# Multi-layer block with feed-forward, attention, recurrent, convolution and state-space mixers

A Trainium2 kernel in Tile, and a series of changes to it. Each change is traced through the code, then its result is given.

Activations lie as 128-partition tiles of 256 tokens. Weights stream from HBM in chunks of eight 128x128 blocks and are split into a high and a low F32R part, and `blockmul` sums three products per block into a one-bank PSUM tile. The `Weights` class loads and splits ahead of use, while `Fill`, `steps`, `late` and `Slots` interleave side work with the main projections. Tiles come from pools whose tags have fixed slot counts, such as six `mm` banks, and a tile gets its slot at its first write. Semaphores and data order come from tracked tile accesses, and `chained` shifts the scheduling priority.

## The inputs

The reference program's inputs, by name, type and shape:

~~~text
x: float32 [1, 256, 1024]
ffn1_w_gate: float32 [2, 1024, 2816]
ffn1_w_up: float32 [2, 1024, 2816]
ffn1_w_down: float32 [2, 2816, 1024]
ffn2_w_gate: float32 [2, 1024, 2816]
ffn2_w_up: float32 [2, 1024, 2816]
ffn2_w_down: float32 [2, 2816, 1024]
norm_pre: float32 [2, 3, 1024]
norm_post: float32 [2, 3, 1024]
ab_w_in: float32 [1, 1024, 2560]
ab_w_out: float32 [1, 1024, 1024]
lru_conv_w: float32 [1, 4, 512]
lru_conv_b: float32 [1, 512]
lru_gate_a_w: float32 [1, 8, 64, 64]
lru_gate_a_b: float32 [1, 8, 64]
lru_gate_x_w: float32 [1, 8, 64, 64]
lru_gate_x_b: float32 [1, 8, 64]
lru_lambda: float32 [1, 512]
c_w_in: float32 [1, 1024, 3072]
c_conv_w: float32 [1, 3, 1024]
c_w_out: float32 [1, 1024, 1024]
c_2: float32 [1, 1024]
ctx_2: float32 [1, 256, 1024]
c_ctx_2: float32 [1024]
ada_w_2: float32 [1, 1024, 9216]
ada_b_2: float32 [1, 9216]
ffn1_norm_pre_2: float32 [1, 1024]
ffn1_norm_post_2: float32 [1, 1024]
ffn1_w_gate_2: float32 [1, 1024, 2816]
ffn1_w_up_2: float32 [1, 1024, 2816]
ffn1_w_down_2: float32 [1, 2816, 1024]
mix_norm_pre_2: float32 [1, 1024]
mix_norm_post_2: float32 [1, 1024]
w_in_2: float32 [1, 1024, 2840]
fourier_w_2: float32 [1, 4, 64, 64]
conv_w_2: float32 [1, 3, 1792]
conv_b_2: float32 [1, 1792]
dt_bias_2: float32 [1, 2, 12]
a_log_2: float32 [1, 2, 12]
d_skip_2: float32 [1, 12]
ssd_norm_2: float32 [1, 768]
w_out_2: float32 [1, 1024, 1024]
ffn2_norm_pre_2: float32 [1, 1024]
ffn2_norm_post_2: float32 [1, 1024]
ffn2_w_gate_2: float32 [1, 1024, 2816]
ffn2_w_up_2: float32 [1, 1024, 2816]
ffn2_w_down_2: float32 [1, 2816, 1024]
~~~

## The kernel

This version passes the check below. Parts that the changes do not touch are left out, as marked.

~~~python
import math
from collections import deque
from contextlib import ExitStack
import numpy as np
import concourse.bass as bass
import concourse.tile as tile
from concourse import mybir
from concourse._compat import with_exitstack
F32 = mybir.dt.float32
F32R = mybir.dt.float32r
I32 = mybir.dt.int32
AF = mybir.ActivationFunctionType
ALU = mybir.AluOpType
PSUM = bass.MemoryType.PSUM
IN_ORDER = mybir.DependencyInfo(mybir.DependencyClass.NoSync, mybir.DependencyReason.DATA)
L = 256
ND = 8
NF = 22
NR = 44
EPS = 1e-6
CH = 8
GRP_X = [int(x) for x in '11,11'.split(",")]
GRP_C = [4, 4, 4, 4, 3, 3]
NW = 5
VEC = [
# ... lines 26 to 30 left out
VOFF = {}
# ... lines 32 to 35 left out
NVEC = _o
CST = [("ident", 128)]
CA = [("cos", 256), ("sin", 256), ("perm", 128), ("causal", 128), ("ga", 512), ("gx", 512)]
CB = [("cl", 512), ("sl", 512), ("cd", 256), ("fw", 256), ("mask", 384), ("group", 6)]
# ... lines 40 to 45 left out
CST_O, NCST = offsets(CST)
CA_O, NCA = offsets(CA)
CB_O, NCB = offsets(CB)
PH = 2048
NX = L + 2
# ... lines 51 to 56 left out
def whole(name, n):
    return [(name, c) for c in range(n)]
WIN = ["dt", "u0", "u1", "b0", "c0", "x0", "x1", "b1", "c1", "x2", "x3", "b2", "c2", "x4", "x5", "b3", "c3",
       "z0", "z1", "z2", "z3", "z4", "z5"]
AB = [("x", j) for j in range(4)] + [(k, j) for j in range(4) for k in "qk"] + [(k, j) for k in "gv" for j in range(4)]
MAIN = (ffn_order("f1_0_gu", "f1_0_dn", GRP_X) + whole("ab_in", 20) + whole("ab_out", 8)
# ... lines 63 to 67 left out
def block_kernel(ctx: ExitStack, tc: tile.TileContext, A: dict):
    nc = tc.nc
    RD = int('0')
    N3 = tuple(int(x) for x in '4,7,5'.split(","))
    FL = int('1')
    LEFT = int('40')
    A0 = int('12')
    MA = [int(x) for x in '32,32'.split(",")]
    MT = [int(x) for x in '168,150,60'.split(",")]
# ... lines 77 to 79 left out
    LT = int('0')
    WS = int('30')
    WT = int('5')
    SK = int('2')
    V, S, T, D = nc.vector, nc.scalar, nc.tensor, nc.sync
    pri = {'f': 50, 'g': 150, 'a': 150, 'm': 100}
    now = [""]
    def chained(c, fn):
        before, now[0] = now[0], c
        k = pri.get(c, 0) - pri.get(before, 0)
        tc.cur_priority += k
        fn()
        tc.cur_priority -= k
        now[0] = before
    def pool(name, space=None):
        kw = {} if space is None else {"space": space}
        return ctx.enter_context(tc.tile_pool(name=name, bufs=1, **kw))
    cp, mw, fw, ap, bp, sp = (pool(n) for n in ("consts", "mainw", "fillw", "acts", "bacts", "small"))
    ps = pool("psum", PSUM)
    def mk(p, tag, bufs):
        def alloc(name, dt=F32):
            return p.tile([128, L], dt, tag=tag, name=name, bufs=bufs)
        return alloc
    aH, aY, aT, aR = mk(ap, "H", int('24')), mk(ap, "Y", 8), mk(ap, "T", int('6')), mk(ap, "R", 2)
    bP, bH, bY, bT = mk(bp, "P", 16), mk(bp, "H", 10), mk(bp, "Y", 8), mk(bp, "T", int('5'))
    def pm(name="pm"):
        return ps.tile([128, 512], F32, tag="mm", name=name, bufs=6)
    def small(name, w, bufs=3):
        return sp.tile([128, w], F32, name=name, bufs=bufs)
    xall = cp.tile([128, ND, L], F32, name="xall")
    vec = cp.tile([128, NVEC], F32, name="vec")
    nc.scalar.dma_start(vec, A["vec"])
    cst = cp.tile([128, NCST], F32, name="cst")
    X = [xall[:, d, :] for d in range(ND)]
    ident = cst[:, 0:128]
    def vc(name, i=0, n=1):
        o, w = VOFF[name]
        return vec[:, o + i:o + i + n]
    ones = cp.tile([128, 128], F32, name="ones")
    V.memset(ones, 1.0)
    hpost = cp.tile([128, 48], F32, name="hpost")
    class Weights:
        def __init__(self, order, p, pre, nraw, nw, nwl=None):
            self.order, self.p, self.pre, self.nraw, self.nw, self.nwl = order, p, pre, nraw, nw, nwl or nw
            self.pos = {key: n for n, key in enumerate(order)}
# ... lines 125 to 127 left out
        def tile(self, tag, dt, bufs):
            return self.p.tile([128, CH * 128], dt, tag=tag, name=self.pre + tag, bufs=bufs)
# ... lines 130 to 132 left out
        def load_to(self, n):
            while self.nd < min(n, len(self.order)):
                name, i = self.order[self.nd]
                self.raws[self.nd] = self.tile("raw", F32, self.nraw)
# ... lines 137 to 142 left out
        def high_to(self, n):
            while self.nh < min(n, len(self.order)):
                self.load_to(self.nh + 1)
                wh = self.tile("wh", F32R, self.nw)
# ... lines 147 to 151 left out
        def split_to(self, n):
            while self.nl < min(n, len(self.order)):
                self.high_to(self.nl + 1)
                wh = self.tiles[self.nl][0]
                wl = self.tile("wl", F32R, self.nwl)
                raw = self.raws.pop(self.nl)
                for s in self.parts(self.nl):
                    chained(self.kind, lambda: V.tensor_tensor(wl[:, s], raw[:, s], wh.bitcast(F32)[:, s], ALU.subtract))
                self.tiles[self.nl] = wh, wl
                self.done[self.nl] = W.cur
                self.nl += 1
                self.load_to(self.nl + self.nraw)
        def ahead(self):
            self.split_to(min(self.cur + self.nwl, self.nh))
            late.turn()
            self.high_to(self.full + self.nw)
        def ready(self, n):
            return n < self.nl and W.cur >= self.done[n] + 2
        def trickle(self):
            if self.nl < self.nh:
                self.split_to(self.nl + 1)
            elif self.nd > self.nh and W.cur >= self.loaded[self.nh] + 4:
                self.high_to(min(self.nh + 1, self.full + self.nw))
        def blk(self, name, i, n=1, m=128):
            c, j = divmod(i, CH)
            k = self.pos[name, c]
            self.cur = max(self.cur, k)
            if k == self.cur:
                self.full = k + (j + n == CH)
            self.split_to(k + 1)
            s = slice(j * 128, j * 128 + (n - 1) * 128 + m)
            return self.tiles[k][0][:, s], self.tiles[k][1][:, s]
    class Late:
        def __init__(self):
            self.t, self.due = 0, []
# ... lines 187 to 190 left out
        def turn(self):
            self.t += 1
            now = [fn for d, fn in self.due if d <= self.t]
            self.due = [x for x in self.due if x[0] > self.t]
            for fn in now:
                fn()
        def drain(self):
            while self.due:
                self.turn()
    late = Late()
    W = Weights(MAIN, mw, "", *(int(x) for x in '4,5,5'.split(",")))
    def blockmul(out, w, x, start, stop):
        (wh, wl), (xh, xl) = w, x
        T.matmul(out, wh, xh, start=start, stop=False)
        T.matmul(out, wh, xl, start=False, stop=False)
        T.matmul(out, wl, xh, start=False, stop=stop)
    def proj(out, name, idx, src, m=128):
        for k, i in enumerate(idx):
            blockmul(out, W.blk(name, i, m=m), src[k], k == 0, k == len(idx) - 1)
    def split(src, alloc, name, lag=False):
        hi = alloc(name + "h", F32R)
        S.activation(hi, src, AF.Copy)
        lo = alloc(name + "l", F32R)
        def low():
            V.tensor_tensor(lo, src, hi.bitcast(F32), ALU.subtract)
        if lag:
            late.put(1, low)
        else:
            low()
        return hi, lo
    def square(src, alloc):
        t = alloc("sq")
        S.activation(t, src, AF.Square)
        return t
    def sums(tiles):
        p = pm("pss")
        for i, a in enumerate(tiles):
            for t in range(2):
                T.matmul(p[:, t:t + 1], a[:, t * 128:t * 128 + 128], ones[:, 0:1],
                         start=(i + t == 0), stop=(i == len(tiles) - 1), skip_group_check=True)
        return p
    def newton(p, w, pre, n=1024.0, eps=None):
        x, r, a = small(pre + "nx", w), small(pre + "nr", w), small(pre + "na", w)
        N = nc.gpsimd if pre in '0' else V
        def scale():
            if eps is None:
                V.tensor_scalar(x, p[:, :w], 1.0 / n, EPS, op0=ALU.mult, op1=ALU.add)
            else:
                V.scalar_tensor_tensor(x, p[:, :w], 1.0 / n, eps, op0=ALU.mult, op1=ALU.add)
        st = [scale,
              lambda: N.tensor_scalar(r.bitcast(I32), x.bitcast(I32), -0.5, float(0x5F200000), op0=ALU.mult, op1=ALU.add)]
        for f, c in ((-0.7039552, 1.68192691), (-0.49998596, 1.49998628)):
            st += [lambda: N.tensor_tensor(a, r, r, ALU.mult),
                   lambda f=f: N.scalar_tensor_tensor(a, a, f, x, op0=ALU.mult, op1=ALU.mult),
                   lambda c=c: N.scalar_tensor_tensor(r, a, c, r, op0=ALU.add, op1=ALU.mult)]
        return r, x, st
    def run(steps):
        for s in steps:
            s()
    def urgent(steps):
        for s in steps:
            chained("n", s)
    def spread(r, p, rows=128):
        for t in range(2):
            T.matmul(p[:, t * 128:t * 128 + 128], r[:, t:t + 1].to_broadcast([128, rows]), ident,
                     start=True, stop=True)
        return p[:, :L]
    class Fill:
        def __init__(self):
            self.items, self.todo, self.open, self.w = deque(), [], 0, None
        def tile(self, name):
            assert self.open < 2
            self.open += 1
            return ps.tile([128, 512], F32, tag="fl", name=name, bufs=2)
        def pe(self, n, *kinds, wait=False):
            done = 0
            while done < n and self.items and self.items[0][0] in kinds:
                _, key, fn, ok = self.items[0]
                if key is not None and RD and not self.w.ready(self.w.pos[key]) or not ok():
                    if not wait:
                        break
                    self.flush()
                    while not ok():
                        step()
                        late.turn()
                self.items.popleft()
                chained("f", fn)
                done += 1
            return done
# ... lines 280 to 289 left out
        def closed(self, n):
            self.open -= n
# ... lines 292 to 294 left out
        def add(self, kind, name, keys, block, done, ends=1, ok=lambda: True):
            st = {}
            for k, key in enumerate(keys):
                def item(k=k):
                    if k == 0:
                        st["p"] = self.tile(name)
                    block(st["p"], k)
                    if k == len(keys) - 1:
                        self.after(lambda: self.free(done, st["p"], ends))
                self.items.append((kind, key, item, (lambda: self.open < 2 and ok()) if k == 0 else lambda: True))
        def step(self, kind, fn, ok):
            self.items.append((kind, None, fn, ok))
    fill = Fill()
    steps = deque()
    def step(n=1):
        while n > 0 and steps:
            chained("s", steps.popleft())
            n -= 1
    mods = [cp.tile([128, 2, 24], F32, name=f"mod{g}") for g in range(3)]
    def ada_steps(units):
        chunks = [(u, b, nv) for u, nv in units for b in range(8)]
        raws, box, out = deque(), {}, []
        def load(u, b, nv):
            raw = fw.tile([128, 1024], F32, tag="araw", name="araw", bufs=2)
            D.dma_start(raw, A["ada"][u * 8 + b])
            raws.append(raw)
        def first():
            box["c"] = cp.tile([128, PH], F32, tag="phase", name="crep")
# ... lines 323 to 326 left out
        def dot(o, x, y, z):
            V.scalar_tensor_tensor(o, x, 1.0, y, op0=ALU.mult, op1=ALU.mult, accum_out=z)
        def second_vector(u, b):
# ... lines 330 to 332 left out
            for k, z in enumerate((mods[u // 3][:, 1, i:i + 1], box["half"][:, b:b + 1])):
                s = slice(k * 512, k * 512 + 512)
                dot(pm("pmod"), raws[0][:, s], c[:, 1024 + k * 512:1536 + k * 512], z)
        def first_vector(u, b, ahead):
            i, raw = u % 3 * 8 + b, raws.popleft()
            dot(raw, raw, box["c"][:, 0:1024], mods[u // 3][:, 0, i:i + 1])
# ... lines 339 to 353 left out
    cx = {"ys": [None] * ND}
    def ctx_act(g, u, alloc, hs):
        h = bT("ch")
        S.activation(h, g[:, :L], AF.Silu)
        V.tensor_tensor(h, u[:, :L], h, ALU.mult)
        hi = split(h, alloc, "ch", True)
        late.put(2, lambda: hs.append(hi))
    def accumulate(p, ys, d, alloc, name):
        if ys[d] is None:
            ys[d] = alloc(name)
# ... lines 364 to 367 left out
        def block(p, k, o):
            blockmul(p[:, :L], fill.w.blk("f1_2_gu", f * 16 + o + k), cx["hl"][k], k == 0, k == 7)
# ... lines 370 to 374 left out
        def block(p, k):
            blockmul(p[:, :L], fill.w.blk("f1_c_dn", b + k), hs[k], k == 0, k == n - 1)
# ... lines 377 to 387 left out
    def new_split(sh=None):
        xh = ap.tile([128, ND, NX], F32R, tag="xh", name="xh", bufs=1)
        xl = ap.tile([128, ND, NX], F32R, tag="xl", name="xl", bufs=1)
# ... lines 391 to 396 left out
        def __init__(self):
            self.ys, self.acc, self.last = [None] * ND, None, None
        def add(self, d, src):
            a, b = self.acc, self.last
            self.last = square(src, aT)
            if a is None:
                self.acc = b
            else:
                V.tensor_tensor(b, a, b, ALU.add)
                self.acc = b
    def scale_y(post, d, cc, pr):
        y = post.ys[d]
        V.scalar_tensor_tensor(y, y, cc[:, d:d + 1], pr, op0=ALU.mult, op1=ALU.mult)
# ... lines 410 to 423 left out
    def transition(lead, xs, gc, post=None, cc=None, w=None, n=N3, kinds="cd"):
# ... lines 425 to 434 left out
        def pair(i, n=1):
            V.tensor_tensor(sq[i], sq[i], sq[i + n], ALU.add)
# ... lines 437 to 452 left out
        run([lambda: pair(0), lambda: pair(2), lambda: low(0), lambda: pair(0, 2), lambda: pair(4), lambda: low(1),
             lambda: pair(6), lambda: pair(4, 2), lambda: pair(0, 4)])
        def lows(ks, ts):
            for k, t in [(k, t) for k in ks for t in ts]:
                p, (name, b, m) = tiles[t], lead[t]
# ... lines 458 to 468 left out
        return tail(xh, xl, nx, tiles, rn, ms)
    def start(lead, xh, xl, gc, tiles):
        sq = []
        def part(d):
# ... lines 473 to 505 left out
        return tail(xh, xl, L, tiles, rn, ms)
    def tail(xh, xl, nx, tiles, rn, ms):
        r = aR("rrow")
        S.activation(r, spread(rn, pm("prs")), AF.Copy)
# ... lines 510 to 513 left out
    def ffn_lead(gu):
        return [(gu, 8 * i, 128) for i in range(4)]
    def ffn(gu, dn, first, groups, post, nxt, shift=False, tick=None):
        xhl, lead, r = first[:3]
        nx = NX if shift else L
# ... lines 519 to 539 left out
        for gi, n in enumerate(groups):
# ... lines 541 to 581 left out
            b0 += n * ND
    def outproj(name, src, post, alloc, lead=None):
        for d in range(ND):
            if lead and d < len(lead):
# ... lines 586 to 594 left out
            S.activation(post.ys[d], p[:, :L], AF.Copy)
    def softplus(out, u, alloc):
        t = {}
        def s0():
# ... lines 599 to 610 left out
        def s3(i):
            V.scalar_tensor_tensor(t["q"], t["q"], 1.0 / i, t["z2"], op0=ALU.add, op1=ALU.mult)
# ... lines 613 to 618 left out
        def __init__(self):
            self.t, self.due = 0, {}
        def later(self, n, fn):
            self.due.setdefault(self.t + n, []).append(lambda c=now[0]: chained(c, fn))
# ... lines 623 to 630 left out
    def load_phase(name, n):
        phase[name] = cp.tile([128, PH], F32, tag="phase", name=name)
        D.dma_start(phase[name][:, :n], A[name])
    def c(name, i=0, w=None):
        o, ww = CA_O[name]
        return phase["ca"][:, o + i:o + i + (w or ww)]
    sp4, nsp4 = cp.tile([128, 4], F32, name="sp4"), cp.tile([128, 4], F32, name="nsp4")
    hb = cp.tile([128, 8], F32, name="hb")
    identr = cp.tile([128, 128], F32R, name="identr")
    causalr = cp.tile([128, 128], F32R, name="causalr")
# ... lines 641 to 648 left out
    def mix_ab(first, post, nxt):
# ... lines 650 to 659 left out
        def conv0(j):
            us[j].append(aH("xc"))
            S.activation(us[j][1], us[j][0], AF.Identity, bias=vc("lru_conv_b", j), scale=vc("lru_conv_w", 12 + j))
# ... lines 663 to 692 left out
        def gelu():
            for j in range(4):
                S.activation(gs[j], gs[j], AF.Gelu_apprx_tanh)
        def rotate(key):
            q = qk[key]
            p = pm("prt")
# ... lines 699 to 703 left out
        def scores(h):
# ... lines 705 to 709 left out
            for t in range(2):
                n, o = 128 * (t + 1), 128 * t
                T.matmul(p[:, o:o + n], q[hp, o:o + 128], k[hp, :n], start=True, stop=False, skip_group_check=True)
                T.matmul(p[:, o + n - 128:o + n], identr, causalr, start=False, stop=True, skip_group_check=True)
            for t in range(2):
                n, o = 128 * (t + 1), 128 * t
                V.tensor_reduce(mx[:, t:t + 1], p[:, o:o + n], mybir.AxisListType.X, ALU.max, negate=True)
                e.append(aT("e"))
                S.activation(e[t][:, :n], p[:, o:o + n], AF.Exp, bias=mx[:, t:t + 1], accum_out=mx[:, 2 + t:3 + t])
            def scale():
                V.reciprocal(mx[:, 2:4], mx[:, 2:4])
                for t in range(2):
                    n = 128 * (t + 1)
                    V.tensor_scalar(e[t][:, :n], e[t][:, :n], mx[:, 2 + t:3 + t], None, op0=ALU.mult)
            slots.later(1, scale)
            slots.later(2, lambda: transpose(h, e))
        def transpose(h, e):
            p = pm("ppt")
            T.transpose(p[:, 0:128], e[0][:, 0:128], ident)
            T.transpose(p[:, 128:256], e[1][:, 0:128], ident)
            T.transpose(p[:, 256:384], e[1][:, 128:256], ident)
            if h % 2 == 0:
                et["half"] = bH("et")
            a, b = bY("et"), et["half"][:, 128 * (h % 2):128 * (h % 2) + 128]
            S.activation(a, p[:, 0:256], AF.Copy)
            S.activation(b, p[:, 256:384], AF.Copy)
            et[h] = a, b
        def attend(h):
            j, hp, vs = h // 2, slice(64 * (h % 2), 64 * (h % 2) + 64), slice((h % 4) * 64, (h % 4) * 64 + 64)
            if h % 2 == 0:
                src[4 + j] = pm("pat")
            p = src[4 + j]
            T.matmul(p[hp, :L], vv[0][h // 4][:, vs], et[h][0], start=True, stop=False, skip_group_check=True)
            T.matmul(p[hp, 128:L], vv[1][h // 4][:, vs], et[h][1], start=False, stop=True,
                     skip_group_check=True)
            if h % 2:
                src[4 + j] = split(p[:, :L], aY, "o", True)
        V.tensor_scalar(r8, r, 0.125, None, op0=ALU.mult)
        for j in range(4):
            W.high_to(w0 + 3 + j)
            us[j] = [aH("lx")]
            V.tensor_tensor(us[j][0], lead[j][:, :L], r, ALU.mult)
            if j % 2:
                W.split_to(w0 + 2 + j)
        fill.flush()
        for j, s in enumerate((0, 3, 6, 9)):
# ... lines 756 to 767 left out
        for i, (kind, j) in enumerate(AB[4:]):
# ... lines 769 to 791 left out
            if i == 15:
                for t in range(2):
                    v0, v1 = aH("v0"), aH("v1")
                    S.activation(v0, pv[t][:, :256], AF.Copy, scale=rn[:, t:t + 1])
                    S.activation(v1, pv[t][:, 256:], AF.Copy, scale=rn[:, t:t + 1])
                    vv.append((v0, v1))
            fill.flush()
# ... lines 799 to 804 left out
        for h in range(8):
            attend(h)
            if h % 2:
                src[h // 2] = split(gs[h // 2], aH, "g", True)
        late.drain()
        tiles = lead_out("ab_out", src, 0, 8)
        fill.flush()
        outproj("ab_out", src, post, aH, tiles)
    def lead_out(name, src, k0, k1, tiles=None):
        tiles = tiles or [pm("po") for _ in range(4)]
        for k in range(k0, k1):
            for d, p in enumerate(tiles):
                blockmul(p[:, :L], W.blk(name, d * 8 + k), src[k], k == 0, k == 7)
        return tiles
    def mix_c(first, post, nxt, tick):
        xhl, lead, r = first[:3]
        w0 = W.cur
        rs2 = aR("rs2")
        V.tensor_tensor(rs2, r, r, ALU.mult)
        src = []
        def gated(pc, pt, j):
            m, o = aT("m"), aT("o")
            S.activation(m, pt[:, :L], AF.Copy)
            V.tensor_tensor(m, pc[:, :L], m, ALU.mult)
            V.tensor_tensor(m, m, rs2, ALU.mult)
            S.activation(o, m, AF.Copy, scale=vc("c_conv_w", 16 + j))
            return m, o
        def conv(pb, m, o, j):
            for s in (1, 2):
                V.scalar_tensor_tensor(o[:, s:], m[:, :L - s], vc("c_conv_w", (2 - s) * 8 + j), o[:, s:],
                                       op0=ALU.mult, op1=ALU.add)
            V.tensor_tensor(o, pb[:, :L], o, ALU.mult)
            src.append(split(o, aH, "o"))
        def tile_of(i):
            if i < 4:
                return lead[i]
            p = pm("pc")
            proj(p[:, :L], "c_in", [i * 8 + k for k in range(8)], xhl)
            W.ahead()
            tick()
            return p
        for j in range(8):
            pc, pt = tile_of(3 * j), tile_of(3 * j + 1)
            m, o = gated(pc, pt, j)
            if j == 0:
                W.split_to(w0 + 3)
            pb = tile_of(3 * j + 2)
            conv(pb, m, o, j)
            if j == 0:
                W.split_to(w0 + 4)
                fill.flush()
        nxt()
        outproj("c_out", src, post, aH)
    def modcols(g, w, gpre, name):
        m = mods[g]
        gs = cp.tile([128, 8], F32, name="gs" + name)
        V.scalar_tensor_tensor(gs, m[:, w, 8:16], 1.0, vc(gpre, 0, 8), op0=ALU.add, op1=ALU.mult)
        return gs, m[:, w, 0:8]
    def gatecols(g, w, gpost, half, name):
        cc = cp.tile([128, 8], F32, name="cc" + name)
# ... lines 865 to 875 left out
        def add(i):
            V.tensor_tensor(sq[2 * i], sq[2 * i], sq[2 * i + 1], ALU.add)
            if i % 2:
                V.tensor_tensor(sq[2 * i - 2], sq[2 * i - 2], sq[2 * i], ALU.add)
            if i == 3:
                V.tensor_tensor(sq[0], sq[0], sq[4], ALU.add)
# ... lines 882 to 889 left out
        def rep():
            box["r"] = spread(box["n"], pm("prs"))
# ... lines 892 to 895 left out
        def low(d, t, s):
            V.scalar_tensor_tensor(out[d][1], t, s, out[d][0].bitcast(F32), op0=ALU.add, op1=ALU.subtract)
# ... lines 898 to 921 left out
        def add(d):
            y = cx["ys"][d]
            V.scalar_tensor_tensor(y, y, cx["cc"][:, d:d + 1], box["r"], op0=ALU.mult, op1=ALU.mult)
            V.tensor_tensor(cx["x2"][d], cx["x2"][d], y, ALU.add)
        return ([load] + factor_steps(lambda: cx["ys"], box) + [lambda d=d: add(d) for d in range(ND)]
                + ctx_norm_steps(lambda: cx["x2"], lambda: cx["g2"], lambda: cx["s2"]))
    aneg = cp.tile([64, 1], F32, name="aneg")
    def dt_steps(box, alloc):
        def a(name):
            return alloc(name)[:NR, :]
        def rest():
# ... lines 933 to 935 left out
            box["tot"] = sp.tile([NR, 1], F32, name="tot", bufs=2)
# ... lines 937 to 939 left out
    def conv0(o, src, j):
        S.activation(o, src, AF.Identity, bias=vc("conv_b", j), scale=vc("conv_w", 14 + j))
    def conv1(o, raw, j):
        V.scalar_tensor_tensor(o[:, 1:], raw[:, :L - 1], vc("conv_w", j), o[:, 1:], op0=ALU.mult, op1=ALU.add)
        V.scalar_tensor_tensor(o[:, :L - 1], raw[:, 1:], vc("conv_w", 28 + j), o[:, :L - 1],
                               op0=ALU.mult, op1=ALU.add)
    wn, bn, xw, h0, ctx_b, ctx_x = [], {}, {}, {}, {}, {}
    def ctx_mixer_items():
        def tile_item(name, i, m, done):
            def block(p, k):
                blockmul(p[:m, :L], fill.w.blk("win_c", i * 8 + k, m=m), cx["hl"][k], k == 0, k == 7)
            fill.add("w", name, [("win_c", i)] * 8, block, done)
        def dt_done(p):
            box = {"u": bH("dtu")[:NR, :]}
            S.activation(box["u"], p[:NR, :L], AF.Identity, bias=vc("dtb")[:NR])
            def weights0():
                cs, da, tot = box["cs"], box["da"], box["tot"]
                cx["wd"] = wd = bH("wd")[:NR, :]
                V.memset(wd, 0.0)
                S.activation(wd[0:12], cs[0:12], AF.Exp, scale=-1.0, bias=tot[0:12])
                V.tensor_tensor(cs[32:44], cs[32:44], da[32:44], ALU.subtract)
                S.activation(wd[32:44], cs[32:44], AF.Exp)
            def weights1():
                wd, dt = cx["wd"], box["dt"]
                V.tensor_tensor(wd[0:12], wd[0:12], dt[0:12], ALU.mult)
                V.tensor_tensor(wd[32:44], wd[32:44], dt[32:44], ALU.mult)
            def turn():
                p = pm("pwn")
                for t in range(2):
                    T.transpose(p[:, t * 64:t * 64 + NR], cx["wd"][:, t * 128:t * 128 + 128], ident[:NR, :NR])
                w = sp.tile([128, 128], F32, name="wn", bufs=1)
                for t in range(2):
                    V.tensor_copy(w[:, 64 * t:64 * t + NR], p[:, 64 * t:64 * t + NR])
                late.put(2, lambda: wn.extend([w[:, :64], w[:, 64:]]))
            steps.extend(dt_steps(box, bH) + [weights0, weights1, lambda: None, turn])
        def conv_done(store, i, j):
            def done(p):
                raw, o = bT("cvr"), bT("cx")
                S.activation(raw, p[:, :L], AF.Copy)
                conv0(o, p[:, :L], j)
                late.put(1, lambda: conv1(o, raw, j))
                late.put(2, lambda: S.activation(o, o, AF.Silu, scale=2.0))
                late.put(3, lambda: store.update({i: o}))
            return done
        def b_turn(j):
            def fn():
                p = pm("pbn")
                for t in range(2):
                    T.transpose(p[:, t * 128:t * 128 + 128], ctx_b[j][:, t * 128:t * 128 + 128], ident)
                bn[j] = bH("bn")
                S.activation(bn[j], p[:, :256], AF.Copy)
            fill.step("w", fn, lambda: j in ctx_b)
        def x_turn(jj):
            def fn():
                for t in range(2):
                    p = pm("pxn")
                    for i in range(2):
                        T.transpose(p[:, i * 128:i * 128 + 128], ctx_x[2 * jj + i][:, t * 128:t * 128 + 128], ident)
                    for dr in range(2):
                        xw[t, dr, jj] = w = (bH if jj == 2 else bY)("xw")
                        per_head(w, p, wn[t], dr, jj)
            fill.step("w", fn, lambda: len(wn) == 2 and 2 * jj + 1 in ctx_x)
        def state(g):
            def fn():
                for dr in range(2):
                    p = pm("ph0")
                    h = 3 * g
                    while h < 3 * g + 3:
                        n = min(3 * g + 3, (h // 4 + 1) * 4) - h
                        o, c = (h - 3 * g) * 64, (h % 4) * 64
                        for t in range(2):
                            T.matmul(p[:, o:o + n * 64], bn[g][:, t * 128:t * 128 + 128],
                                     xw[t, dr, h // 4][:, c:c + n * 64], start=(t == 0), stop=(t == 1))
                        h += n
                    h0[g, dr] = bP("h0")
                    S.activation(h0[g, dr][:, :192], p[:, :192], AF.Copy)
            fill.step("s", fn, lambda: True)
        tile_item("pdtc", 0, NR, dt_done)
        for j in range(4):
            tile_item("pwc", 1 + j, 128, conv_done(ctx_b, j, 10 + j))
            if j:
                b_turn(j - 1)
# ... lines 1022 to 1028 left out
        for g in range(4):
            state(g)
    def per_head(w, p, cols, dr, jj):
        wcol = cols[:, 32 * dr + 4 * jj:32 * dr + 4 * jj + 4]
        V.tensor_tensor(w.rearrange("p (h e) -> p h e", h=4), p[:, :256].rearrange("p (h e) -> p h e", h=4),
                        wcol[:, :, None].to_broadcast([128, 4, 64]), ALU.mult)
# ... lines 1035 to 1040 left out
    def mix_ssd(first, post, nxt):
# ... lines 1042 to 1044 left out
        def c(name, i=0, w=None):
            o, ww = CB_O[name]
            return phase["cb"][:, o + i:o + i + (w or ww)]
        slots = Slots()
        T_, box = {}, {}
        xd, cbm, yt, src, f1 = {}, {}, [None] * 6, [], {}
        rows = {}
        def take(name, p):
            kind, j = name[0], int(name[1]) if name[1].isdigit() else 0
            m = NR if kind == "d" else 128
            s, t = small("sw", 1, 6), (aH if kind in "du" else aT)("wr")
            S.activation(s[:m], p[:m, L:L + 1], AF.Copy)
            V.tensor_tensor(t[:m], p[:m, :L], r[:m], ALU.mult)
            if kind == "d":
                box["u"] = t[:NR]
                def bias():
                    V.tensor_tensor(s[:NR], s[:NR], vc("dtb")[:NR], ALU.add)
                    V.tensor_scalar(t[:NR], t[:NR], s[:NR], None, op0=ALU.add)
                steps.extend([bias] + dt_steps(box, aH) + [decays, turned, spread_out])
            elif kind == "u":
                T_[name] = t
                slots.later(2, lambda: S.activation(t, t, AF.Identity, bias=s))
            elif kind == "z":
                T_[name] = z = aY("z")
                slots.later(1, lambda: V.tensor_scalar(z, t, s, 0.5, op0=ALU.add, op1=ALU.mult))
                slots.later(2, lambda: S.activation(t, z, AF.Tanh))
                slots.later(3, lambda: V.scalar_tensor_tensor(z, t, 1.0, z, op0=ALU.add, op1=ALU.mult))
            else:
                jj, o, th = {"c": 0, "x": 4, "b": 10}[kind] + j, aH(name), bT("th")
                def centre():
                    S.activation(t, t, AF.Identity, bias=s)
                    conv0(o, t, jj)
                def store():
                    V.scalar_tensor_tensor(o, th, 1.0, o, op0=ALU.add, op1=ALU.mult)
                    T_[name] = o
                slots.later(2, centre)
                slots.later(3, lambda: conv1(o, t, jj))
                slots.later(4, lambda: S.activation(th, o, AF.Tanh))
                slots.later(5, store)
        def decays():
            rows["AT"] = AT = aR("AT")[:NR, :]
            V.memset(AT, 0.0)
            V.tensor_copy(AT[0:12], box["cs"][0:12])
            V.tensor_tensor(AT[32:44], box["da"][32:44], box["cs"][32:44], ALU.subtract)
            hi, lo = aH("ATh", F32R)[:NR, :], aH("ATl", F32R)[:NR, :]
            S.activation(hi, AT, AF.Copy)
            V.tensor_tensor(lo, AT, hi.bitcast(F32), ALU.subtract)
            rows["AT2"] = hi, lo
            rows["dg"] = dg = sp.tile([NR, NR], F32, name="dg", bufs=1)
            V.tensor_scalar(dg, ident[:NR, :NR], box["tot"], None, op0=ALU.mult)
        def turned():
            p = pm("pnat")
            for t in range(2):
                for i, sr in enumerate((rows["AT"], box["dt"])):
                    T.transpose(p[:, 128 * t + 64 * i:128 * t + 64 * i + NR], sr[:, t * 128:t * 128 + 128], ident[:NR, :NR])
            T.matmul(p[:, 256:256 + NR], ones[:NR, :], rows["dg"], start=True, stop=True)
            rows["p"] = p
        def spread_out():
            p = rows["p"]
            w = sp.tile([128, 320], F32, name="nat", bufs=1)
            for i in range(5):
                V.tensor_copy(w[:, 64 * i:64 * i + NR], p[:, 64 * i:64 * i + NR])
            rows["nA"] = w[:, 0:64], w[:, 128:192]
            rows["dn"] = w[:, 64:128], w[:, 192:256]
            rows["tot"] = w[:, 256:320]
        def x_turn(jj):
            for t in range(2):
                p = pm("pxn")
                for i in range(2):
                    T.transpose(p[:, i * 128:i * 128 + 128], T_[f"x{2 * jj + i}"][:, t * 128:t * 128 + 128], ident)
                for dr in range(2):
                    xd[t, dr, jj] = w = (bH if jj == 2 else bP)("xd")
                    per_head(w, p, rows["dn"][t], dr, jj)
        def masked(g):
            for t in range(2):
                p = pm("pcb")
                T.matmul(p[:, :L], T_[f"b{g}"][:, t * 128:t * 128 + 128], T_[f"c{g}"], start=True, stop=True)
                for dr in range(2):
                    cbm[g, t, dr] = m = bY("cbm")
                    if t == dr:
                        V.tensor_tensor(m, p[:, :L], c("mask", 128 * dr, 256), ALU.mult)
                    else:
                        mask = c("mask", 256 * dr, 128)
                        V.tensor_tensor(m[:, :128], p[:, 128 * t:128 * t + 128], mask, ALU.mult)
        def head(h):
            g = h // 3
            ar = pm("par")
            big = fw.tile([128, 1024], F32, tag=("raw", "araw", "wh", "wl")[h % 4], name="seg", bufs=2)
            es = []
            for dr in range(2):
                i = 32 * dr + h
                for k in range(2):
                    T.matmul(ar[:, 256 * dr:256 * dr + 256], identr[:NR, i:i + 1].to_broadcast([NR, 128]),
                             rows["AT2"][k], start=(k == 0), stop=(k == 1))
            for dr in range(2):
                i = 32 * dr + h
                e, o = big[:, 256 * dr:256 * dr + 256], big[:, 512 + 128 * dr:640 + 128 * dr]
                S.activation(e, ar[:, 256 * dr:256 * dr + 256], AF.Relu, bias=rows["nA"][dr][:, i:i + 1], scale=-1.0)
                t = 1 - dr
                S.activation(o, ar[:, 256 * dr + 128 * t:256 * dr + 128 * t + 128], AF.Relu,
                             bias=rows["nA"][t][:, i:i + 1], scale=-1.0)
                es += [(e, 0, 256, dr, dr), (o, 128 * t, 128, t, dr)]
            def exps():
                S.activation(big[:, 0:768], big[:, 0:768], AF.Exp, scale=-1.0)
                for dr in range(2):
                    i = 32 * dr + h
                    eo = (aT, bT)[dr]("eo")
                    S.activation(eo, ar[:, 256 * dr:256 * dr + 256], AF.Exp, bias=rows["tot"][:, i:i + 1] if dr else 0.0)
                    es.append((eo, 0, L, None, dr))
            def mults():
                for e, lo, n, t, dr in es:
                    V.tensor_tensor(e, e, T_[f"c{g}"] if t is None else cbm[g, t, dr][:, :n], ALU.mult)
            slots.later(1, exps)
            slots.later(2, mults)
            slots.later(3, lambda: combine(h, es))
        def combine(h, es):
            j, hp = h // 2, slice(64 * (h % 2), 64 * (h % 2) + 64)
            if h % 2 == 0:
                yt[j] = fill.tile("py")
# ... lines 1164 to 1173 left out
            if h % 2:
                yt[j] = y = aH("yt")
                V.scalar_tensor_tensor(y, T_[f"x{j}"], vc("d_skip", j), p[:, :L], op0=ALU.mult, op1=ALU.add)
                fill.open -= 1
        def fourier1():
            for j in range(2):
                for t in range(2):
                    p = pm("pf1")
                    T.matmul(p[:, :256], T_[f"u{j}"][:, t * 128:t * 128 + 128], c("cd"), start=True, stop=True)
                    f1[j, t] = bH("f1")
                    S.activation(f1[j, t], p[:, :256], AF.Copy)
        def fourier2():
            for j in range(2):
                p = pm("pf2")
                for t in range(2):
                    T.matmul(p[:, :L], f1[j, t][:, :128], c("cl", t * 256, 256), start=(t == 0), stop=False)
                    T.matmul(p[:, :L], f1[j, t][:, 128:], c("sl", t * 256, 256), start=False, stop=(t == 1))
                f1[j] = f1[j, 0]
                S.activation(f1[j], p[:, :L], AF.Copy)
        def fourier3():
            for j in range(2):
                p = pm("pf3")
                T.matmul(p[:, :L], c("fw", j * 128, 128), f1[j], start=True, stop=True)
                src.append(split(p[:, :L], aH, "fo"))
        def gate(j):
            V.tensor_tensor(yt[j], yt[j], T_[f"z{j}"], ALU.mult)
            rows[j] = square(yt[j], aY)
        def group_sums(b):
            p = pm("pgn")
            for j in range(3):
                for t in range(2):
                    T.matmul(p[:, 2 * t:2 * t + 2], rows[3 * b + j][:, t * 128:t * 128 + 128], c("group", 2 * j, 2),
                             start=(j + t == 0), stop=(j == 2), skip_group_check=True)
            rows["g"], _, st = newton(p, 4, "g", 192.0)
            run(st)
        def group_scale(b):
            r4 = rows["g"]
            for j in range(3):
                p = pm("pgr")
                if j == 1:
                    spread(r4[:, 0::2], p[:64], 64)
                    spread(r4[:, 1::2], p[64:], 64)
                else:
                    spread(r4[:, j // 2::2], p)
                jj = 3 * b + j
                V.scalar_tensor_tensor(yt[jj], yt[jj], vc("ssd_norm", jj), p[:, :L], op0=ALU.mult, op1=ALU.mult)
                src.append(split(yt[jj], aH, "ys"))
        plan = {}
        def at(s, fn, c):
            plan.setdefault(s, []).append(lambda: chained(c, fn))
        at(3, fourier1, "o")
        at(5, fourier2, "o")
        at(7, fourier3, "o")
        for jj, s in ((0, 7), (1, 11), (2, 15)):
            at(s, lambda jj=jj: x_turn(jj), "x")
        for g, s in ((0, 6), (1, 9), (2, 13), (3, 16)):
            at(s, lambda g=g: masked(g), "k")
        for h in range(12):
            at(6 + h, lambda h=h: head(h), "h")
        for j in range(6):
            at(max(11 + 2 * j, 16 + j), lambda j=j: gate(j), "h")
        at(19, lambda: group_sums(0), "h")
        last = len(WIN) - 4
        def slot(s):
            step(4)
            slots.next()
            for fn in plan.get(s, []):
                fn()
# ... lines 1242 to 1244 left out
        take("u1", lead[2])
        W.split_to(w0 + 3)
        take("b0", lead[3])
        W.high_to(w0 + 5)
        fill.flush()
        for s in range(last):
            i = s + 4
            p = pm("pw")
            proj(p[:, :NX], "win_x", [i * 8 + k for k in range(8)], xhl)
            W.ahead()
            chained("t", lambda: take(WIN[i], p))
            fill.pe(3 if s < 5 else 1000, "w", "s", wait=s >= 5)
# ... lines 1257 to 1269 left out
    def npre(l, i):
        return vc("norm_pre", (l * 3 + i) * 8, 8)
    def npost(l, i):
        o = (l * 3 + i) * 8
        return vc("norm_post", o, 8) if i == 1 else hpost[:, o:o + 8]
    def ticks(total, n, kind, mods_n=0, skip=SK):
        st = {"n": 0, "done": 0, "ada": 0}
        def fn():
            st["n"] += 1
            step(1)
            while ada and st["ada"] < mods_n * st["n"] // n:
                st["ada"] += 1
                chained("a", ada.popleft())
            if skip < st["n"] <= n:
                st["done"] += fill.pe(total * (st["n"] - skip) // (n - skip) - st["done"], *kind)
            fill.flush()
# ... lines 1286 to 1292 left out
    def left():
        return sum(i[0] in "cd" for i in fill.items)
    nxt = {}
    def split_next(sh=None):
        def fn():
            nxt["xs"] = new_split(sh() if sh else None)
# ... lines 1299 to 1339 left out
        def fn():
            m1["gs"], sh = modcols(g, 0, gpre, name)
            m1["cc"] = gatecols(g, 0, gpost, half, name)
            nxt["xs"] = new_split(sh)
# ... lines 1344 to 1347 left out
    first = transition(ffn_lead("f1_2_gu"), nxt["xs"], m1["gs"], post, npost(1, 2), first[4])
    fill.pe(1000, *"cd", wait=True)
    cc = m1["cc"]
    post = Post()
# ... lines 1352 to 1381 left out
def blocks(w, kmajor=False):
    K, N = w.shape
    return w.reshape(K // 128, 128, N // 128, 128).transpose(2, 0, 1, 3)
# ... lines 1385 to 1388 left out
def flat(b):
    return b.reshape(-1, 128, 128)
def pack_gu(wg, wu, ch):
    return chunked(flat(np.stack([blocks(wg), blocks(wu)], axis=1)), ch)
def pack_dn(wd, groups, ch):
    b = blocks(wd)
    out, f = [], 0
# ... lines 1396 to 1399 left out
def wide(w, wid):
    K = w.shape[0]
    return w.reshape(K // 128, 128, wid // 128, 128).transpose(0, 2, 1, 3).reshape(-1, 128, 128)
def pad_cols(w, n):
    return np.pad(w, ((0, 0), (0, n - w.shape[1])))
def colv(v):
    return np.asarray(v, np.float32).reshape(-1, 128).T
# ... lines 1407 to 1413 left out
def layout(I):
    I = {k: np.asarray(v) for k, v in I.items()}
# ... lines 1416 to 1501 left out
def kernel(**inputs):
# ... lines 1503 to 1506 left out
    for name, a in layout(inputs).items():
        arrays[f"in_{name}_dram"] = a
        args[name] = nc.dram_tensor(f"in_{name}_dram", a.shape, mybir.dt.from_np(a.dtype), kind="ExternalInput").ap()
    args["out"] = nc.dram_tensor("out_0_dram", (128, 8, L), F32, kind="ExternalOutput").ap()
# ... lines 1511 to 1516 left out
~~~

## The check

Each version is built for the chip and then run in the instruction-level simulator with its race detector on. The run must end, and the outputs must be finite and agree with the reference within bounds. A version can fail by a data race (a PSUM bank conflict among them), a semaphore race, a deadlock, NaN or inf, wrong values, a read of memory that it has not written, or a refusal by the build. The simulator fills memory that was never written with NaN and refuses most reads of bytes that still belong to an earlier tile. Tile gives a tile its slot at its first write; tiles of one tag take their slots in the order in which the code first writes them, while other ready work may be reordered; a deadlock over slots is found when the kernel is built.

## Change 1, to the kernel above

~~~diff
--- before.py
+++ after.py
@@ -227,22 +227,22 @@
         for i, a in enumerate(tiles):
             for t in range(2):
                 T.matmul(p[:, t:t + 1], a[:, t * 128:t * 128 + 128], ones[:, 0:1],
-                         start=(i + t == 0), stop=(i == len(tiles) - 1), skip_group_check=True)
+                         start=(i == 0), stop=(i == len(tiles) - 1), skip_group_check=True)
         return p
     def newton(p, w, pre, n=1024.0, eps=None):
         x, r, a = small(pre + "nx", w), small(pre + "nr", w), small(pre + "na", w)
-        N = nc.gpsimd if pre in '0' else V
         def scale():
             if eps is None:
                 V.tensor_scalar(x, p[:, :w], 1.0 / n, EPS, op0=ALU.mult, op1=ALU.add)
             else:
                 V.scalar_tensor_tensor(x, p[:, :w], 1.0 / n, eps, op0=ALU.mult, op1=ALU.add)
         st = [scale,
-              lambda: N.tensor_scalar(r.bitcast(I32), x.bitcast(I32), -0.5, float(0x5F200000), op0=ALU.mult, op1=ALU.add)]
+              lambda: V.tensor_scalar(r.bitcast(I32), x.bitcast(I32), 1, None, op0=ALU.logical_shift_right),
+              lambda: V.tensor_scalar(r.bitcast(I32), r.bitcast(I32), -1, 0x5F200000, op0=ALU.mult, op1=ALU.add)]
         for f, c in ((-0.7039552, 1.68192691), (-0.49998596, 1.49998628)):
-            st += [lambda: N.tensor_tensor(a, r, r, ALU.mult),
-                   lambda f=f: N.scalar_tensor_tensor(a, a, f, x, op0=ALU.mult, op1=ALU.mult),
-                   lambda c=c: N.scalar_tensor_tensor(r, a, c, r, op0=ALU.add, op1=ALU.mult)]
+            st += [lambda: V.tensor_tensor(a, r, r, ALU.mult),
+                   lambda f=f: V.scalar_tensor_tensor(a, a, f, x, op0=ALU.mult, op1=ALU.mult),
+                   lambda c=c: V.scalar_tensor_tensor(r, a, c, r, op0=ALU.add, op1=ALU.mult)]
         return r, x, st
     def run(steps):
         for s in steps:
@@ -725,9 +725,9 @@
             slots.later(2, lambda: transpose(h, e))
         def transpose(h, e):
             p = pm("ppt")
-            T.transpose(p[:, 0:128], e[0][:, 0:128], ident)
-            T.transpose(p[:, 128:256], e[1][:, 0:128], ident)
-            T.transpose(p[:, 256:384], e[1][:, 128:256], ident)
+            T.matmul(p[:, 0:128], e[0][:, 0:128], ident, start=True, stop=True)
+            T.matmul(p[:, 128:256], e[1][:, 0:128], ident, start=True, stop=True)
+            T.matmul(p[:, 256:384], e[1][:, 128:256], ident, start=True, stop=True)
             if h % 2 == 0:
                 et["half"] = bH("et")
             a, b = bY("et"), et["half"][:, 128 * (h % 2):128 * (h % 2) + 128]
@@ -966,7 +966,8 @@
             def turn():
                 p = pm("pwn")
                 for t in range(2):
-                    T.transpose(p[:, t * 64:t * 64 + NR], cx["wd"][:, t * 128:t * 128 + 128], ident[:NR, :NR])
+                    T.matmul(p[:, t * 64:t * 64 + NR], cx["wd"][:, t * 128:t * 128 + 128], ident[:NR, :NR],
+                             start=True, stop=True)
                 w = sp.tile([128, 128], F32, name="wn", bufs=1)
                 for t in range(2):
                     V.tensor_copy(w[:, 64 * t:64 * t + NR], p[:, 64 * t:64 * t + NR])
@@ -985,7 +986,8 @@
             def fn():
                 p = pm("pbn")
                 for t in range(2):
-                    T.transpose(p[:, t * 128:t * 128 + 128], ctx_b[j][:, t * 128:t * 128 + 128], ident)
+                    T.matmul(p[:, t * 128:t * 128 + 128], ctx_b[j][:, t * 128:t * 128 + 128], ident,
+                             start=True, stop=True)
                 bn[j] = bH("bn")
                 S.activation(bn[j], p[:, :256], AF.Copy)
             fill.step("w", fn, lambda: j in ctx_b)
@@ -994,7 +996,8 @@
                 for t in range(2):
                     p = pm("pxn")
                     for i in range(2):
-                        T.transpose(p[:, i * 128:i * 128 + 128], ctx_x[2 * jj + i][:, t * 128:t * 128 + 128], ident)
+                        T.matmul(p[:, i * 128:i * 128 + 128], ctx_x[2 * jj + i][:, t * 128:t * 128 + 128], ident,
+                                 start=True, stop=True)
                     for dr in range(2):
                         xw[t, dr, jj] = w = (bH if jj == 2 else bY)("xw")
                         per_head(w, p, wn[t], dr, jj)
@@ -1096,7 +1099,8 @@
             p = pm("pnat")
             for t in range(2):
                 for i, sr in enumerate((rows["AT"], box["dt"])):
-                    T.transpose(p[:, 128 * t + 64 * i:128 * t + 64 * i + NR], sr[:, t * 128:t * 128 + 128], ident[:NR, :NR])
+                    T.matmul(p[:, 128 * t + 64 * i:128 * t + 64 * i + NR], sr[:, t * 128:t * 128 + 128],
+                             ident[:NR, :NR], start=True, stop=True)
             T.matmul(p[:, 256:256 + NR], ones[:NR, :], rows["dg"], start=True, stop=True)
             rows["p"] = p
         def spread_out():
@@ -1111,7 +1115,8 @@
             for t in range(2):
                 p = pm("pxn")
                 for i in range(2):
-                    T.transpose(p[:, i * 128:i * 128 + 128], T_[f"x{2 * jj + i}"][:, t * 128:t * 128 + 128], ident)
+                    T.matmul(p[:, i * 128:i * 128 + 128], T_[f"x{2 * jj + i}"][:, t * 128:t * 128 + 128], ident,
+                             start=True, stop=True)
                 for dr in range(2):
                     xd[t, dr, jj] = w = (bH if jj == 2 else bP)("xd")
                     per_head(w, p, rows["dn"][t], dr, jj)
@@ -1203,7 +1208,7 @@
             for j in range(3):
                 for t in range(2):
                     T.matmul(p[:, 2 * t:2 * t + 2], rows[3 * b + j][:, t * 128:t * 128 + 128], c("group", 2 * j, 2),
-                             start=(j + t == 0), stop=(j == 2), skip_group_check=True)
+                             start=(j == 0), stop=(j == 2), skip_group_check=True)
             rows["g"], _, st = newton(p, 4, "g", 192.0)
             run(st)
         def group_scale(b):
~~~

The change gives both column groups in `sums` and `group_sums` their own `start`, runs `newton` wholly on the vector engine with a shift-based integer seed, and replaces PE transposes by matmuls against `ident`. Two things are to be checked: whether each column's partial sum survives the other column's `start` in the same bank, and whether the two integer steps leave a valid seed in `r`.

`group_sums` fills one `pm` tile, `[128, 512]` fp32, which is a single 2 KiB bank. It issues j = 0, t = 0 into columns 0:2 with `start`, then j = 0, t = 1 into columns 2:4, now also with `start`. The Trainium skill's page "PSUM — Partial Sum Buffer" states that such a matmul clears the written-bits of the whole bank over the quadrants it writes, here all four, and leaves the data. So j = 1, t = 0 finds the bits of columns 0:2 clear and overwrites; j = 2 adds to that. Columns 0:2 keep two of three products. `sums` loses tile 0 from column 0 likewise when it gets more than one tile.

The seed is sound. `x` is positive, so the shift halves its pattern, dropping the lowest bit. The fp32 multiply-add rounds by under 100 units of `r`'s last place, about 1e-5.

`scale` still divides by 192, so `r` is too large for tokens 0 to 127 in the channel group that holds tile j = 0. `group_scale` multiplies `yt[jj]` by it, and the output is wrong.

Verdict: it gives wrong values.

Result: the version gave wrong values.

~~~text
output 0 (1, 256, 1024): relative error 1.668e+00 (under 2e-2 is asked for); farthest at (0, 8, 756): 40.348907470703125 for 1.3375072479248047
~~~

## Change 2, to the kernel above

~~~diff
--- before.py
+++ after.py
@@ -816,6 +816,29 @@
             for d, p in enumerate(tiles):
                 blockmul(p[:, :L], W.blk(name, d * 8 + k), src[k], k == 0, k == 7)
         return tiles
+    def out_tiles():
+        banks = [pm("po") for _ in range(4)]
+        return [banks[d // 2][:, 256 * (d % 2):256 * (d % 2) + L] for d in range(ND)]
+    def out_block(name, src, tiles, k, d, first, last):
+        (wh, wl), (xh, xl), p = W.blk(name, k * 8 + d), src[k], tiles[d]
+        T.matmul(p, wh, xh, start=first and d % 2 == 0, stop=False, skip_group_check=True)
+        T.matmul(p, wh, xl, start=False, stop=False, skip_group_check=True)
+        T.matmul(p, wl, xh, start=False, stop=last, skip_group_check=True)
+    def out_part(name, src, tiles, k):
+        for d in range(ND):
+            out_block(name, src, tiles, k, d, k == 0, k == 7)
+        W.ahead()
+    def out_end(name, src, tiles, ks, post, alloc):
+        for i, d in enumerate((0, 2, 4, 6, 1, 3, 5, 7)):
+            for k in ks:
+                out_block(name, src, tiles, k, d, k == 0, k == 7)
+            if i == int('0'):
+                W.ahead()
+            if i == int('6'):
+                W.split_to(W.cur + int('5'))
+            post.ys[d] = alloc("y")
+            post.add(d, tiles[d])
+            S.activation(post.ys[d], tiles[d], AF.Copy)
     def mix_c(first, post, nxt, tick):
         xhl, lead, r = first[:3]
         w0 = W.cur
@@ -1070,7 +1093,12 @@
                 slots.later(2, lambda: S.activation(t, z, AF.Tanh))
                 slots.later(3, lambda: V.scalar_tensor_tensor(z, t, 1.0, z, op0=ALU.add, op1=ALU.mult))
             else:
-                jj, o, th = {"c": 0, "x": 4, "b": 10}[kind] + j, aH(name), bT("th")
+                jj, th = {"c": 0, "x": 4, "b": 10}[kind] + j, bT("th")
+                if kind == "c":
+                    cbm[j] = fw.tile([128, 1024], F32, tag=("araw", "raw")[j // 2], name="cbm", bufs=2)
+                    o = cbm[j][:, 768:1024]
+                else:
+                    o = aH(name)
                 def centre():
                     S.activation(t, t, AF.Identity, bias=s)
                     conv0(o, t, jj)
~~~

The change adds output-projection helpers with two blocks per PSUM bank, and moves the `c` tiles of `take` into `fw` slots tagged `araw` and `raw`. Two things are to be checked: whether the last reads of each `c` tile can finish without the `seg` tile of `head` that awaits its slot, and whether earlier users of `araw` and `raw` free their slots before `conv0` writes `o`.

Head 1 takes its `seg` from `("raw", "araw", "wh", "wl")[h % 4]`, which is `araw` with two slots. `("araw", "raw")[j // 2]` puts c0 and c1 there too. c1 is `WIN[8]`, taken at s = 4 with `centre` two slots on; `head(1)` is planned at 7. Both slots are therefore c tiles when head 1 first writes `seg`.

c0 is released after `mults` of heads 0, 1 and 2 has multiplied `eo` by `T_["c0"]`. Head 1's `eo` reads `ar`, and accesses to one PSUM bank of a tile keep code order, so it follows the Relu that reads `ar` into `seg`. `seg` waits for c0's slot, and c0 waits for that `eo`. c1 needs heads 3 to 5, and head 5's `seg` stands behind head 1's in `araw`. Neither slot comes free. Later `eo` and `wr` tiles queue behind in tag `T`, so `par` and `pw` tiles fill the six `mm` slots.

The earlier `araw` users in the printed code are loads read by `dot`, which uses no c tile. No printed line outside the output helpers calls them.

Verdict: it deadlocks.

Result: the version deadlocked.

~~~text
DeadlockException: Deadlock detected!
Tile xh_19773 (needed by I-19775, InstActivation from kernel.py::393) is waiting for a slot of tag 'xh' (without tag= or offset=, a tile's tag is its name) of pool 'acts' (bufs=1); all of that tag's slots are held by xh_17472.
Tile seg_18932 (needed by I-18937, InstActivation from kernel.py::1170) is waiting for a slot of tag 'araw' of pool 'fillw' (bufs=2); all of that tag's slots are held by cbm_18293, cbm_18569.
Tile pw_19160 (needed by I-19161, InstMatmult from kernel.py::204) is waiting for a slot of tag 'mm' of pool 'psum' (bufs=6); all of that tag's slots are held by par_18931, par_18995, par_19078, par_19150, pw_19005, pw_19088.
[cut]
~~~

## Change 3, to the kernel above

~~~diff
--- before.py
+++ after.py
@@ -231,18 +231,18 @@
         return p
     def newton(p, w, pre, n=1024.0, eps=None):
         x, r, a = small(pre + "nx", w), small(pre + "nr", w), small(pre + "na", w)
-        N = nc.gpsimd if pre in '0' else V
         def scale():
             if eps is None:
                 V.tensor_scalar(x, p[:, :w], 1.0 / n, EPS, op0=ALU.mult, op1=ALU.add)
             else:
                 V.scalar_tensor_tensor(x, p[:, :w], 1.0 / n, eps, op0=ALU.mult, op1=ALU.add)
         st = [scale,
-              lambda: N.tensor_scalar(r.bitcast(I32), x.bitcast(I32), -0.5, float(0x5F200000), op0=ALU.mult, op1=ALU.add)]
+              lambda: V.tensor_scalar(r.bitcast(I32), x.bitcast(I32), 1, None, op0=ALU.logical_shift_right),
+              lambda: V.tensor_scalar(r.bitcast(I32), r.bitcast(I32), -1, 0x5F200000, op0=ALU.mult, op1=ALU.add)]
         for f, c in ((-0.7039552, 1.68192691), (-0.49998596, 1.49998628)):
-            st += [lambda: N.tensor_tensor(a, r, r, ALU.mult),
-                   lambda f=f: N.scalar_tensor_tensor(a, a, f, x, op0=ALU.mult, op1=ALU.mult),
-                   lambda c=c: N.scalar_tensor_tensor(r, a, c, r, op0=ALU.add, op1=ALU.mult)]
+            st += [lambda: V.tensor_tensor(a, r, r, ALU.mult),
+                   lambda f=f: V.scalar_tensor_tensor(a, a, f, x, op0=ALU.mult, op1=ALU.mult),
+                   lambda c=c: V.scalar_tensor_tensor(r, a, c, r, op0=ALU.add, op1=ALU.mult)]
         return r, x, st
     def run(steps):
         for s in steps:
~~~

The change runs every `newton` step on the vector engine and forms the integer seed by a logical right shift followed by a multiply-add, instead of one multiply by -0.5 and add. Two things are to be checked: whether the shift and the multiply-add on `I32` views leave a seed in `r` that two iterations refine within bounds, and whether every caller runs the lengthened `st` before reading `r`.

`x` is a mean of squares plus a small term, so its sign bit is 0 and the logical shift halves its bit pattern but for the dropped lowest bit, writing `r` and leaving `x` for the iterations. The next step computes `0x5F200000` minus that pattern in place. The Trainium skill's page "VectorE: DVE Perf Modes" says integer operands are converted to fp32, exact only below 2^24. The constant has 10 significant bits and is exact; spacings of 64 to 128 near 2^30 cost under 100 units of `r`'s last place, about 1e-5. The seed times the root of `x` lies between 0.866 and 0.919. The first pair of constants brings it within 7e-4 of 1, the second within about 1e-6, far inside the bound.

`st` grows from eight entries to nine. `run` and `urgent` loop with `for s in steps`, whatever the length. `group_sums`, the one printed caller, calls `run(st)` before `group_scale` reads `rows["g"]`. For its prefix "g", `pre in '0'` was false, so `N` was already `V` and the six iteration steps keep their operations and bound `f` and `c`.

Verdict: it passes the check.

Result: the version passed the check.

## Change 4, to the kernel above

~~~diff
--- before.py
+++ after.py
@@ -725,9 +725,9 @@
             slots.later(2, lambda: transpose(h, e))
         def transpose(h, e):
             p = pm("ppt")
-            T.transpose(p[:, 0:128], e[0][:, 0:128], ident)
-            T.transpose(p[:, 128:256], e[1][:, 0:128], ident)
-            T.transpose(p[:, 256:384], e[1][:, 128:256], ident)
+            T.matmul(p[:, 0:128], e[0][:, 0:128], ident, start=True, stop=True)
+            T.matmul(p[:, 128:256], e[1][:, 0:128], ident, start=True, stop=True)
+            T.matmul(p[:, 256:384], e[1][:, 128:256], ident, start=True, stop=True)
             if h % 2 == 0:
                 et["half"] = bH("et")
             a, b = bY("et"), et["half"][:, 128 * (h % 2):128 * (h % 2) + 128]
@@ -966,7 +966,8 @@
             def turn():
                 p = pm("pwn")
                 for t in range(2):
-                    T.transpose(p[:, t * 64:t * 64 + NR], cx["wd"][:, t * 128:t * 128 + 128], ident[:NR, :NR])
+                    T.matmul(p[:, t * 64:t * 64 + NR], cx["wd"][:, t * 128:t * 128 + 128], ident[:NR, :NR],
+                             start=True, stop=True)
                 w = sp.tile([128, 128], F32, name="wn", bufs=1)
                 for t in range(2):
                     V.tensor_copy(w[:, 64 * t:64 * t + NR], p[:, 64 * t:64 * t + NR])
~~~

The change replaces the PE transposes in the attention function `transpose` and in `turn` by single matmuls against `ident` with `start` and `stop` set. Two things are to be checked: whether the result columns already in `ppt` and `pwn` keep their data when a later matmul sets `start` in that bank, and whether every element of `e` and `cx["wd"]` entering the contractions is written and finite.

`ppt` is one bank with three results in columns 0:128, 128:256 and 256:384; `pwn` has two, in 0:44 and 64:108. Each range gets one matmul with `start=True`. The Trainium skill's page "PSUM — Partial Sum Buffer" says that `start` clears written-bits and not data, and that bytes the matmul does not write stay readable. No later matmul accumulates into these ranges of the tile, so the cleared bits are never consulted. The activations and `V.tensor_copy` read the data itself.

A matmul gives the stationary operand's transpose times `ident`, so each element is one value plus zeros, provided that all inputs are finite. `e[0]` is written over 0:128 and `e[1]` over 0:256, exactly the slices used. They are Exp of a score minus its row maximum, scaled by the reciprocal of the row sum, hence at most about 1. `V.memset(wd, 0.0)` writes all 44 rows, so rows 12 to 31 are zeros. Rows 0:12 and 32:44 all reach `per_head`, so the version it starts from already needs them finite. Both results are the transposes.

Verdict: it passes the check.

Result: the version passed the check.

## Change 5, to the kernel above

~~~diff
--- before.py
+++ after.py
@@ -985,7 +985,8 @@
             def fn():
                 p = pm("pbn")
                 for t in range(2):
-                    T.transpose(p[:, t * 128:t * 128 + 128], ctx_b[j][:, t * 128:t * 128 + 128], ident)
+                    T.matmul(p[:, t * 128:t * 128 + 128], ctx_b[j][:, t * 128:t * 128 + 128], ident,
+                             start=True, stop=True)
                 bn[j] = bH("bn")
                 S.activation(bn[j], p[:, :256], AF.Copy)
             fill.step("w", fn, lambda: j in ctx_b)
~~~

The change replaces the two PE transposes of `ctx_b[j]` in `b_turn` by single matmuls against `ident` with `start` and `stop` set. Two things are to be checked: whether the first half of `pbn` keeps its data when the second matmul sets `start` in the same bank, and whether the operand order yields the transpose of a fully written, finite `ctx_b[j]` in `bn[j]`.

`pbn` is one `pm` tile and so one bank. The matmul for t = 0 writes columns 0:128, the one for t = 1 writes 128:256, each as the only contribution to its range. The second `start` clears the written-bits of the whole bank, the first half included, but not its data. No matmul with `start=False` follows into this tile, so those bits decide nothing. `S.activation(bn[j], p[:, :256], AF.Copy)` reads the data after both writes.

The stationary operand is `ctx_b[j][:, t * 128:t * 128 + 128]`, channels by tokens, and the moving one is `ident`. The product is the operand transposed, tokens by channels, in the same columns as before. Each element is one value plus 127 zero products, so the whole block must be finite. `conv0` writes all 256 columns of `o`, `conv1` adds to them, and Silu covers the tile. Only then does `store.update({i: o})` run, and the step is held by `j in ctx_b`. `state` already contracts over all of `bn[g]`, so finite values were needed there too. `bn[j]` is unchanged.

Verdict: it passes the check.

Result: the version passed the check.
